# A change to a kernel

A Trainium2 kernel in raw Bass. Each change is traced through the code before it is run; then its result is given, and at the end why.

## The inputs

From the reference program:

~~~python
D_MODEL = 1024
BATCH = 1
SEQ = 4096
DEPTH = 1
DEC_BATCH = 1
DEC_SEQ = 64
PAST_LEN = 4096
CHUNK = 64
RET_HEADS = 4
RET_DK = D_MODEL // 8
RET_DV = D_MODEL // 8
RET_WIDTH = RET_HEADS * RET_DV
ATT_HEAD_DIM = 64
ATT_Q_HEADS = (D_MODEL // 2) // ATT_HEAD_DIM
ATT_KV_HEADS = 2
ATT_GROUP = ATT_Q_HEADS // ATT_KV_HEADS
ATT_WIDTH = ATT_Q_HEADS * ATT_HEAD_DIM
WINDOW = 128
MIX_WIDTH = RET_WIDTH + ATT_WIDTH
IN_WIDTH = (2 * RET_HEADS * RET_DK + RET_HEADS * RET_DV + RET_WIDTH
            + ATT_WIDTH + 2 * ATT_KV_HEADS * ATT_HEAD_DIM + ATT_WIDTH)
ROPE_BASE = 10000.0
NORM_EPS = 1e-6
GN_EPS = 1e-5
kernel_name = "hymba_retention_swa_sink_stream_step"
_drawn_inputs = setup_inputs
def setup_inputs(seed: int = 0) -> dict:
    key = jax.random.key(seed)
    ks = jax.random.split(key, 16)
    f = jnp.float32
    D = D_MODEL
    x_prompt = jax.random.normal(ks[0], (BATCH, SEQ, D), f)
    x_sample = jax.random.normal(ks[1], (DEC_BATCH, DEC_SEQ, D), f)
    c_prompt = jax.random.normal(ks[2], (BATCH, D), f)
    c_sample = jax.random.normal(ks[3], (DEC_BATCH, D), f)
    state_ret = 0.5 * jax.random.normal(ks[4], (DEPTH, DEC_BATCH, RET_HEADS, RET_DK, RET_DV), f)
    cache_k = jax.random.normal(ks[5], (DEPTH, DEC_BATCH, WINDOW, ATT_KV_HEADS, ATT_HEAD_DIM), f)
    cache_v = jax.random.normal(ks[6], (DEPTH, DEC_BATCH, WINDOW, ATT_KV_HEADS, ATT_HEAD_DIM), f)
    norm_g = 1.0 + 0.02 * jax.random.normal(ks[7], (DEPTH, D), f)
    w_ada = 0.5 * jax.random.normal(ks[8], (DEPTH, D, 3 * D), f) * D ** -0.5
    b_ada = 0.01 * jax.random.normal(ks[9], (DEPTH, 3 * D), f)
    w_in = jax.random.normal(ks[10], (DEPTH, D, IN_WIDTH), f) * D ** -0.5
    sink = 0.5 * jax.random.normal(ks[11], (DEPTH, ATT_Q_HEADS), f)
    w_out = jax.random.normal(ks[12], (DEPTH, MIX_WIDTH, D), f) * MIX_WIDTH ** -0.5
    final_g = 1.0 + 0.02 * jax.random.normal(ks[13], (D,), f)
    return {"x_prompt": x_prompt, "x_sample": x_sample, "c_prompt": c_prompt, "c_sample": c_sample,
            "state_ret": state_ret, "cache_k": cache_k, "cache_v": cache_v,
            "norm_g": norm_g, "w_ada": w_ada, "b_ada": b_ada, "w_in": w_in, "sink": sink,
            "w_out": w_out, "final_g": final_g}
def setup_inputs(seed=0):
    import zlib
    import numpy as np
    out = dict(_drawn_inputs(seed))
    spreads = {}
    factors = {'sink': 38.765, 'final_g': 7.524}
    for name, (base, spread) in spreads.items():
        noise = np.random.default_rng([zlib.crc32(name.encode()), seed]).standard_normal(out[name].shape)
        drawn = base * np.exp(spread * noise) if base else spread * noise
        out[name] = __import__('jax').numpy.asarray(drawn.astype(out[name].dtype))
    for name, factor in factors.items():
        out[name] = (out[name] * factor).astype(out[name].dtype)
    return out
~~~

## The kernel

This version passes the check below. Parts that the changes do not touch are left out, as marked.

~~~python
import itertools
from contextlib import ExitStack
import concourse.bass as bass
from concourse import mybir
F32 = mybir.dt.float32
F32R = mybir.dt.float32r
ALU = mybir.AluOpType
ACT = mybir.ActivationFunctionType
P = 128
D = 1024
KC = D // P
SEQ = 4096
NT = SEQ // P
SAMPLE = NT
HALF = P // 2
COLS = 512
RH = 4
DK = 128
HD = 64
# ... lines 20 to 22 left out
KV = 256
# ... lines 24 to 28 left out
def build_program(nc, x_prompt, x_sample, c_prompt, c_sample, state_ret, cache_k, cache_v, norm_g, w_ada,
# ... lines 30 to 34 left out
    with ctx:
# ... lines 36 to 55 left out
        zero = small[:, 25:26]
# ... lines 57 to 98 left out
        aqk_row = sb("aqk_row", [P, 4, 160])
        aqk_f = sb("aqk_f", [P, 4, 5, 32])
        aq_h = sb("aq_h", [P, 4, P], F32R)
        aq_l = sb("aq_l", [P, 4, P], F32R)
        ak_h = sb("ak_h", [P, 3, P], F32R)
        ak_l = sb("ak_l", [P, 3, P], F32R)
        v_rows = [sb(f"v_row{u}", [P, P]) for u in range(2)]
        v_prev = sb("v_prev", [P, P])
        a_gates = [sb(f"a_gate{u}", [P, COLS]) for u in range(2)]
        g_t = sb("g_t", [P, 4, 4, 32])
        yr_in = sb("yr_in", [P, COLS])
        yr_f = sb("yr_f", [P, 4, P])
        o_part = yr_f[:, :, :].rearrange("p k r -> p (k r)")
        yh = sb("yh", [P, KC, P], F32R)
        yl = sb("yl", [P, KC, P], F32R)
        out_gate = sb("out_gate", [P, D])
# ... lines 115 to 118 left out
        old_keys_t = old_k[:, 1]
        tiny_b = sb("tiny_b", [P, 80])
        neg_sink = tiny_b[:, 0:8]
# ... lines 122 to 124 left out
        sums = tiny_b[:, 32:56].rearrange("p (n s) -> p n s", s=3)
        den = tiny_b[:, 56:64]
        rden = tiny_b[:, 64:72]
        sinks = tiny_b[:, 72:80]
        xts = [xt0, xt1]
# ... lines 130 to 132 left out
        bank = [ctx.enter_context(nc.psum_tensor(f"bank{i}", [P, COLS], F32)) for i in range(8)]
# ... lines 134 to 136 left out
        qv_b, kg_b, out0_b, out1_b = bank[0:4]
# ... lines 138 to 140 left out
        c_tanh, c_ready, const_set, ada_used, mod_rows_out, mod_transposed, mod_ready = (
            sem(n) for n in ("c_tanh", "c_ready", "const_set", "ada_used", "mod_rows_out",
                             "mod_transposed", "mod_ready"))
        w_hi_done, w_lo_done, gate_rows, gate_stored, b_rows_loaded = (
            sem(n) for n in ("w_hi_done", "w_lo_done", "gate_rows", "gate_stored", "b_rows_loaded"))
# ... lines 146 to 159 left out
        fixed_loaded, out_tab_loaded, last_yr_loaded, hb_loaded, yr_loaded, cache_loaded, newer_loaded, older_v_loaded, kv_out = (
            sem(n) for n in ("fixed_loaded", "out_tab_loaded", "last_yr_loaded", "hb_loaded", "yr_loaded", "cache_loaded", "newer_loaded",
                             "older_v_loaded", "kv_out"))
        xb_loaded = [sem(f"xb{u}_loaded") for u in range(2)]
        y_stored = [sem(f"y{u}_stored") for u in range(2)]
        b_set, b_split, bh_hi, zb_ready = (sem(n) for n in ("b_set", "b_split", "bh_hi", "zb_ready"))
        kv_done, aq_done, qk_turned, qk_hi, qk_lo, v_shifted, old_turned = (
            sem(n) for n in ("kv_done", "aq_done", "qk_turned", "qk_hi", "qk_lo", "v_shifted", "old_turned"))
        aqk_stored, aqk_loaded, g_stored, g_loaded = (
            sem(n) for n in ("aqk_stored", "aqk_loaded", "g_stored", "g_loaded"))
        p_stored = [sem(f"p{half}_stored") for half in range(2)]
        p_loaded = [sem(f"p{half}_loaded") for half in range(2)]
        sb_ready, max_done, bias_done, sarg_done, exp_done, pt_done, pv_ready = (
            sem(n) for n in ("sb_ready", "max_done", "bias_done", "sarg_done", "exp_done", "pt_done", "pv_ready"))
        ag_tanh, ag_done, den_done, rden_done, gate_scaled, gate_turned, ya_done, ya_hi, ya_lo = (
            sem(n) for n in ("ag_tanh", "ag_done", "den_done", "rden_done", "gate_scaled", "gate_turned", "ya_done",
                             "ya_hi", "ya_lo"))
# ... lines 177 to 180 left out
        yr_hi, yr_split, o0_ready, o1_ready, o0_read, o1_read, x0_added, x1_added = (
            sem(n) for n in ("yr_hi", "yr_split", "o0_ready", "o1_ready", "o0_read", "o1_read", "x0_added", "x1_added"))
# ... lines 183 to 185 left out
        def wait(eng, s, value):
            if not (isinstance(value, int) and value <= 0):
                eng.wait_ge(s, value)
# ... lines 189 to 192 left out
        def heads(ap, n=RH):
            return ap.rearrange("p (h d) -> p h d", h=n)
# ... lines 195 to 215 left out
        split_pieces = [n for n, p in enumerate(pieces) if p[0] in ("w", "kv")]
# ... lines 217 to 258 left out
        def phase_tiles(eng, slot, last, lead=1):
# ... lines 260 to 266 left out
        def key_rows(rows):
            return aqk_row[rows, :, P:P + 32]
        def by_blocks(ap):
            return ap.rearrange("p (j e c) -> p e j c", j=4, e=2)
        def blocked(ap):
            return ap.rearrange("p (e j c) -> p e j c", e=2, j=4)
        def h_of(i, t):
            return (yh, yl) if static(i) and t == 1 else (hh0, hl0)
        def y_of(i, t):
            return (hh0, hl0) if static(i) and t == SAMPLE else (yh, yl)
        def key_slots(ak, u):
            return ak[:, 0:3:2, :] if u else ak[:, 1:2, :]
        def window(ak, rows, u, c):
            first = P * u + HALF * c
            return ak[rows, :, :].rearrange("p s r -> p (s r)")[:, first:first + 3 * HALF]
        def pair_of(aq, half):
            return aq[:, 2 * half:2 * half + 2, :].rearrange("p c (t l r) -> p (c t) l r", t=2, l=2)
        def quarter(cols, b):
            return cols[32 * b:32 * (b + 1)]
# ... lines 286 to 295 stand in the diff
            return static(i) and t in (0, SAMPLE)
        @block.sync
        def _(sp):
# ... lines 299 to 405 left out
            def aqk_out(i, u):
                t = 2 * i + u
                wait(sp, kv_done, t + 1)
                wait(sp, aq_done, t + 1)
                if static(i) and t == SAMPLE:
                    sp.wait_ge(newer_loaded, 32)
                store_blocks(aqk_dram[t], aqk_row, aqk_stored)
                if static(i) and t in (NT - 1, SAMPLE):
                    k_new, v_new = (k_prompt, v_prompt) if t == NT - 1 else (k_sample, v_sample)
                    sp.dma_start(k_new.rearrange("p (b c) -> p b c", b=4), key_rows(slice(0, P))).then_inc(kv_out, 16)
                    sp.dma_start(v_new, v_rows[u][:, :]).then_inc(kv_out, 16)
            def aqk_in(i, u):
                t = 2 * i + u
                wait(sp, aqk_stored, 4 * 16 * (t + 1))
                if static(i) and t in (NT - 1, SAMPLE):
                    sp.wait_ge(kv_out, 32 * (t - NT + 2))
                sp.dma_start(aqk_row[:, :, :].rearrange("p b n -> p (b n)"), aqk_dram[t]).then_inc(aqk_loaded, 16)
# ... lines 423 to 433 left out
            sp.dma_start(out_gate[:, :], gate_dram[0:1, :].partition_broadcast(P)).then_inc(out_tab_loaded, 16)
            sp.dma_start(fin_g[:, :], final_g.partition_broadcast(P)).then_inc(out_tab_loaded, 16)
            load_blocks(yr_in, yr_dram[0], yr_loaded)
            def slot_b(i, u):
                t = 2 * i + u
# ... lines 439 to 444 stand in the diff
                if static(i) and t == SAMPLE:
                    sp.wait_ge(qk_turned, t)
                    sp.dma_start(key_rows(slice(0, HALF)), cache_k[HALF:P, :].rearrange("p (b c) -> p b c", b=4)
                                 ).then_inc(newer_loaded, 16)
                    sp.wait_ge(v_shifted, t - 1)
                    sp.dma_start(v_rows[u][0:HALF, :], cache_v[HALF:P, :]).then_inc(newer_loaded, 16)
                if static(i) and t == SAMPLE + 1:
# ... lines 452 to 469 stand in the diff
                    sp.dma_start(out_gate[:, :], gate_dram[1:2, :].partition_broadcast(P)).then_inc(out_tab_loaded, 16)
                if not static(i) or t >= 3:
                    wait(sp, fin_done, t - 2)
                    if static(i) and t - 3 == SAMPLE:
                        sp.dma_start(y_sample, xts[1 - u][HALF:P, :]).then_inc(y_stored[1 - u], 16)
# ... lines 475 to 504 left out
        def _(pool):
# ... lines 506 to 539 left out
            def slot_b(i, u):
                t = 2 * i + u
                if not static(i) or t >= 3:
# ... lines 543 to 546 left out
                    nc.gpsimd.tensor_tensor(meansq, meansq, norm_eps, ALU.add).then_inc(fmean_done, 1)
                    wait(pool, fmean_done, t - 2)
                    nc.gpsimd.tensor_tensor(rstd, meansq, neg_half[:, 0:1], ALU.pow).then_inc(frstd_done, 1)
                if static(i) and t == SAMPLE + 1:
                    pool.wait_ge(y_stored[0], 16 * (NT // 2))
                    nc.gpsimd.memset(xt0[0:HALF, :], 0.0).then_inc(b_set, 1)
                if not static(i) or 1 <= t < SAMPLE:
                    wait(pool, pv_ready, t)
                    nc.gpsimd.tensor_tensor(v_prev[:, :], v_rows[1 - u][:, :], zero.to_broadcast([P, P]),
                                            ALU.add).then_inc(v_shifted, 1)
            phase_tiles(pool, slot_b, SAMPLE + 3, lead=2)
        @block.scalar
        def _(act):
            act.wait_ge(c_loaded, 48)
            nc.scalar.activation(c_th, c_in, ACT.Tanh, scale=0.5).then_inc(c_tanh, 1)
# ... lines 562 to 568 left out
            def modulate(i, u, sample=False, chunks=range(KC)):
# ... lines 570 to 579 left out
                for k in chunks:
# ... lines 581 to 585 left out
                    last = nc.scalar.activation(hf[:, k, lo:P], src, ACT.Identity, bias=h_shift[:, k, c:c + 1],
                                                scale=h_scale[:, k, c:c + 1])
                last.then_inc(h_done, 1)
            def split_hb(i, u):
                t = 2 * i + u
                wait(act, hb_loaded, 16 * (t + 1))
                if static(i) and t == 0:
                    act.wait_ge(za_ready, 4 * (SAMPLE + 1))
# ... lines 594 to 600 stand in the diff
                front = not static(i) or t <= SAMPLE
                back = not static(i) or t >= 1
# ... lines 603 to 642 left out
            def softmax(i, u, half):
# ... lines 644 to 648 left out
                for g in range(2):
                    scores_g = s_banks[2 * half + g]
                    for c in range(2):
                        m = 4 * half + 2 * g + c
                        whole, part = 2 * c * P, P + c * HALF
                        nc.scalar.activation(p_out[:, :, g, 2 * c, :],
                                             scores_g[:, whole:whole + P].rearrange("p (b c) -> p b c", b=4), ACT.Exp,
                                             bias=s_bias[:, m:m + 1], scale=SCORE_SCALE, accum_out=sums[:, m, 0:1])
                        nc.scalar.activation(p_out[:, 2 * c:2 * c + 2, g, 1, :],
                                             scores_g[:, part:part + HALF].rearrange("p (b c) -> p b c", b=2), ACT.Exp,
                                             bias=s_bias[:, m:m + 1], scale=SCORE_SCALE, accum_out=sums[:, m, 1:2])
# ... lines 660 to 684 stand in the diff
                    wait(act, x0_added, t - 2)
                    wait(act, fsum_done, t - 3)
                    nc.scalar.activation(squares[:, 0:COLS], xr[:, 0:COLS], ACT.Square, scale=D ** -0.5, accum_out=ssq[:, 0:1]).then_inc(fsq0_done, 1)
                    wait(act, x1_added, t - 2)
                    wait(act, fsq0_done, t - 2)
                    nc.scalar.activation(squares[:, COLS:D], xr[:, COLS:D], ACT.Square, scale=D ** -0.5, accum_out=ssq[:, 1:2]).then_inc(fsq_done, 1)
                if ending:
                    softmax(*prev, 0)
                    softmax(*prev, 1)
# ... lines 694 to 741 stand in the diff
            V = nc.vector
            dve.wait_ge(c_tanh, 1)
# ... lines 744 to 765 left out
            def split_hb(i, u):
                t = 2 * i + u
                wait(dve, bh_hi, t + 1)
                V.tensor_tensor(h_of(i, t)[1][:, :, :], hf[:, :, :], h_of(i, t)[0][:, :, :].bitcast(F32),
                                ALU.subtract).then_inc(b_split, 1)
# ... lines 771 to 780 left out
            def slot(i, u):
                t = 2 * i + u
                front = not static(i) or t <= SAMPLE
                back = not static(i) or t >= 1
# ... lines 785 to 810 left out
                if back:
# ... lines 812 to 820 left out
                    for h in range(RH):
                        cols = slice(h * DK, (h + 1) * DK)
# ... lines 823 to 910 left out
            front = slice(0, KC // 2)
# ... lines 912 to 915 left out
            back = slice(KC // 2, KC)
# ... lines 917 to 927 left out
            def row_max(i, u, half):
# ... lines 929 to 949 left out
            def turn_p(i, u, half):
                t = 2 * i + u
                wait(dve, p_loaded[half], 16 * (t + 1))
                wait(dve, pv_ready, t)
                V.transpose(s_row[:, half].rearrange("p b n -> p (b n)"),
                            p_in[:, half].rearrange("p b n -> p (b n)")).then_inc(pt_done, 1)
            def split_yr(i, u):
# ... lines 957 to 971 left out
                y_hi, y_lo = y_of(i, t)
                if static(i) and t in (0, SAMPLE):
                    dve.wait_ge(zb_ready, 3 * 2 if t == 0 else 3 * (SAMPLE + 1))
                else:
                    wait(dve, o1_ready, t)
# ... lines 977 to 982 stand in the diff
                mid = not static(i) or 1 <= t <= SAMPLE + 1
# ... lines 984 to 1015 stand in the diff
                    wait(dve, frstd_done, t - 2)
                    V.scalar_tensor_tensor(xts[1 - u][:, :], xts[1 - u][:, :], rstd, fin_g[:, :], ALU.mult, ALU.mult).then_inc(fin_done, 1)
# ... lines 1018 to 1047 stand in the diff
                    split_hb(*nxt)
                if mid:
                    turn_p(*prev, 1)
                if static(i) and t == 0:
                    for n in range(B_OUT_LATE, len(pieces)):
                        split_lo(dve, n)
                if static(i) and t == NT - 1:
# ... lines 1055 to 1104 stand in the diff
            mm = nc.tensor.matmul
            def dense(out, xh, xl, weights, part=(0, 1, 2), chunks=range(KC), first=True, last=True):
                w_hi, w_lo = weights
                passes = [(xh, w_hi), (xh, w_lo), (xl, w_hi)]
                for n in part:
                    a, b = passes[n]
                    for k in chunks:
                        ins = mm(out, a[:, k, :], b[:, k, :], start=first and n == part[0] and k == chunks[0],
                                 stop=last and n == part[-1] and k == chunks[-1])
                return ins
            def group(g):
                return wh[:, g], wl[:, g]
# ... lines 1117 to 1136 left out
            def dense_first(out, g):
# ... lines 1138 to 1154 left out
                pe.wait_ge(w_lo_done, 2 * g + 2)
                return dense(out, hh0, hl0, group(g), part=(1,), first=False)
            def dense_kv(i, u):
                t = 2 * i + u
                wait(pe, b_split, t + 1)
# ... lines 1160 to 1165 stand in the diff
            def slot(i, u):
                t = 2 * i + u
                front = not static(i) or t <= SAMPLE
                back = not static(i) or t >= 1
                first = static(i) and t == 0
# ... lines 1171 to 1227 left out
                if front:
                    wait(pe, zk_read, t + 1)
                    early, late = ((0, 2), (1,)) if first else ((0, 1), (2,))
# ... lines 1231 to 1253 left out
            def scores(i, u):
                t = 2 * i + u
                if static(i) and t == 0:
                    pe.wait_ge(b_set, 2)
                wait(pe, qk_hi, t + 1)
                wait(pe, qk_lo, t + 1)
                for half in range(2):
                    wait(pe, exp_done, 2 * (t - 1) + half + 1)
                    for c in range(2):
                        for n, (q, k) in enumerate(((aq_h, ak_h), (aq_h, ak_l), (aq_l, ak_h))):
                            for g in range(2):
                                rows = slice(g * HD, (g + 1) * HD)
                                last = mm(s_banks[2 * half + g][:, c * 3 * HALF:(c + 1) * 3 * HALF],
                                          q[rows, 2 * half + c, :],
                                          window(k, rows, u, c), start=n == 0, stop=n == 2, tile_position=(g * HD, 0))
                    last.then_inc(sb_ready, 1)
            def weigh(i, u):
                t = 2 * i + u
                if static(i) and t == SAMPLE:
                    pe.wait_ge(older_v_loaded, 32)
                    pe.wait_ge(newer_loaded, 32)
                else:
                    wait(pe, v_shifted, t)
                wait(pe, kv_done, t + 1)
                wait(pe, ag_done, SAMPLE + 1 if static(i) and t == NT - 1 else t + 1)
                wait(pe, o0_read, t)
                wait(pe, pt_done, 2 * t + 2)
                p_t = s_row[:, :, :, :].rearrange("p h i (g k r) -> p (h i) g k r", g=2, k=3)
                for c in range(2):
                    v = v_rows[u] if c else v_prev
                    for g in range(2):
                        cols = slice(g * HD, (g + 1) * HD)
                        mm(weighed(i, t, c)[cols, :], v[:, cols], p_t[:, :, g, 2 * c, :], start=True, stop=False,
                           tile_position=(0, g * HD))
                for g in range(2):
                    cols = slice(g * HD, (g + 1) * HD)
                    for c in range(2):
                        rows = slice(c * HALF, (c + 1) * HALF)
                        v = v_prev if c else v_rows[u]
# ... lines 1293 to 1322 stand in the diff
                        wait(pe, ya_hi, t - 1)
                        wait(pe, ya_lo, t - 1)
                        wait(pe, o0_read, t - 2)
                        dense(out0_b[:, :], *y, group(2)).then_inc(o0_ready, 1)
                        wait(pe, o1_read, t - 2)
# ... lines 1328 to 1333 left out
                    else:
                        wait(pe, o0_read, t - 2)
                        dense(out0_b[:, :], *y, group(2), chunks=range(4), last=False)
                        wait(pe, o1_read, t - 2)
                        dense(out1_b[:, :], *y, group(3), chunks=range(4), last=False)
                        wait(pe, ya_hi, t - 1)
# ... lines 1340 to 1346 stand in the diff
                    weigh(*prev)
            phase_tiles(pe, slot_b, SAMPLE + 2, lead=2)
def tables():
# ... lines 1350 to 1396 left out
~~~

## The check

Each version is built for the chip and then run in the instruction-level simulator with its race detector on. The run must end, and the outputs must be finite and agree with the reference within bounds. A version can fail by a data race, a semaphore race, a deadlock, NaN or inf, wrong values, a read of memory that it has not written, or a refusal by the build. The simulator fills memory that was never written with NaN and refuses most reads of bytes that still belong to an earlier tile.

## Change 1, to the kernel above

~~~diff
--- before.py
+++ after.py
@@ -286,10 +286,10 @@
         def queries_f(half):
             return aqk_f[:, :, 2 * half:2 * half + 2, :]
         def weighed(i, t, c):
-            second = kg_b if static(i) and t >= NT - 1 else out0_b
+            second = kg_b if static(i) and (t == 0 or t >= NT - 1) else out0_b
             return (second if c else qv_b)[:, 0:KV]
         def ag_bank(i, t):
-            return out0_b if static(i) and t == 0 else kg_b
+            return (out0_b, out1_b)[t] if static(i) and t <= 1 else kg_b
         def static(i):
             return isinstance(i, int)
         def pe_turns(i, t):
@@ -439,6 +439,7 @@
                 front = not static(i) or 1 <= t <= SAMPLE
                 mid = not static(i) or 1 <= t <= SAMPLE + 1
                 prev = (i + (u - 1) // 2, (u + 1) % 2)
+                starting = static(i) and t in (1, 2)
                 if not static(i) or 1 <= t < SAMPLE:
                     wait(sp, b_split, t + 1)
                     sp.dma_start(hf[:, :, :].rearrange("p k r -> p (k r)"), h_dram[t + 1]).then_inc(hb_loaded, 16)
@@ -452,18 +453,21 @@
                     sp.wait_ge(pv_ready, t - 1)
                     for again in range(2):
                         sp.dma_start(v_prev[HALF * again:HALF * (again + 1), :], cache_v[0:HALF, :]).then_inc(older_v_loaded, 16)
+                if starting:
+                    aqk_out(i, u)
+                    aqk_in(i, u)
                 if mid:
                     for half in range(2):
                         wait(sp, exp_done, 2 * (t - 1) + half + 1)
                         store_blocks(p_dram[2 * (t - 1) + half], p_in[:, half], p_stored[half])
                     p_back(*prev, 0)
-                if front:
+                if front and not starting:
                     aqk_out(i, u)
                 if mid:
                     p_back(*prev, 1)
                     wait(sp, gate_scaled, t)
                     store_blocks(g_dram[t - 1], a_gates[1 - u][:, :].rearrange("p (b n) -> p b n", b=4), g_stored)
-                if front:
+                if front and not starting:
                     aqk_in(i, u)
                 if static(i) and t == SAMPLE + 2:
                     sp.wait_ge(o1_read, NT)
@@ -594,7 +598,7 @@
                 if static(i) and t == 1:
                     act.wait_ge(out_ready, SAMPLE + 1)
                 else:
-                    wait(act, zb_ready, 3 * t)
+                    wait(act, zb_ready, 3 if static(i) and t == 2 else 3 * t)
                 nc.scalar.activation(h_of(i, t)[0][:, :, :], hf[:, :, :], ACT.Copy).then_inc(bh_hi, 1)
             def slot(i, u):
                 t = 2 * i + u
@@ -660,25 +664,74 @@
                 wait(act, sarg_done, n)
                 nc.scalar.activation(sums[:, 4 * half:4 * half + 4, 2], sink_arg[:, 4 * half:4 * half + 4],
                                      ACT.Exp).then_inc(exp_done, 1)
+            def kv_rows_out(i, u):
+                t = 2 * i + u
+                wait(act, zb_ready, 3 * t + 1)
+                wait(act, qk_turned, t)
+                wait(act, v_shifted, t - 1)
+                rows = slice(HALF if static(i) and t == SAMPLE else 0, P)
+                nc.scalar.activation(key_rows(rows), kg_b[rows, 0:P].rearrange("p (b c) -> p b c", b=4), ACT.Copy)
+                nc.scalar.activation(v_rows[u][rows, :], kg_b[rows, P:2 * P], ACT.Copy).then_inc(kv_done, 1)
+            def aq_rows_out(i, u):
+                t = 2 * i + u
+                wait(act, zb_ready, 3 * t + 2)
+                for g in range(2):
+                    last = nc.scalar.activation(aqk_row[:, 2 * g:2 * g + 2, 0:P].rearrange("p e (j c) -> p e j c", j=4),
+                                                by_blocks(qv_b[:, g * KV:(g + 1) * KV]), ACT.Copy)
+                last.then_inc(aq_done, 1)
+            def gate_tanh(i, u):
+                t = 2 * i + u
+                wait(act, zb_ready, 3 * t + 3)
+                wait(act, gate_turned, t - 1)
+                for g in range(2):
+                    cols = slice(g * KV, (g + 1) * KV)
+                    last = nc.scalar.activation(blocked(a_gates[u][:, cols]), by_blocks(ag_bank(i, t)[:, cols]), ACT.Tanh, scale=0.5)
+                last.then_inc(ag_tanh, 1)
+            def gated_hi(i, t):
+                wait(act, ya_done, t - 1)
+                if static(i) and t == 2:
+                    act.wait_ge(zb_ready, 3 * 2)
+                wait(act, o1_ready, t - 2)
+                nc.scalar.activation(y_of(i, t - 2)[0][:, 4:8, :].rearrange("p j (i r) -> p j i r", i=4),
+                                     g_t[:, :, :, :].rearrange("p i j r -> p j i r"), ACT.Copy).then_inc(ya_hi, 1)
+            def queries_hi(i, u):
+                t = 2 * i + u
+                wait(act, qk_turned, t + 1)
+                wait(act, sb_ready, 2 * t)
+                for half in range(2):
+                    nc.scalar.activation(pair_of(aq_h, half), queries_f(half), ACT.Copy)
+                if static(i) and t == SAMPLE:
+                    act.wait_ge(old_turned, 1)
+                    nc.scalar.activation(ak_h[:, 0, :], old_keys_t, ACT.Copy)
+                nc.scalar.activation(key_slots(ak_h, u).rearrange("p s (i r) -> p s i r", i=4),
+                                     aqk_f[:, :, 4, :].unsqueeze(1).to_broadcast([P, 1 + u, 4, 32]),
+                                     ACT.Copy).then_inc(qk_hi, 1)
+            def first_tiles():
+                split_hb(1, 0)
+                kv_rows_out(0, 1)
+                aq_rows_out(0, 1)
+                gate_tanh(0, 1)
+                softmax(0, 0, 0)
+                softmax(0, 0, 1)
+                queries_hi(0, 1)
+                kv_rows_out(1, 0)
+                aq_rows_out(1, 0)
+                softmax(0, 1, 0)
+                softmax(0, 1, 1)
+                gated_hi(1, 2)
+                gate_tanh(1, 0)
+                split_hb(1, 1)
+                queries_hi(1, 0)
             def slot_b(i, u):
                 t = 2 * i + u
                 front = not static(i) or t <= SAMPLE
                 mid = not static(i) or 1 <= t <= SAMPLE + 1
                 back = not static(i) or 2 <= t <= SAMPLE + 2
                 prev = (i + (u - 1) // 2, (u + 1) % 2)
-                def kv_rows_out():
-                    wait(act, zb_ready, 3 * t + 1)
-                    wait(act, qk_turned, t)
-                    wait(act, v_shifted, t - 1)
-                    rows = slice(HALF if static(i) and t == SAMPLE else 0, P)
-                    nc.scalar.activation(key_rows(rows), kg_b[rows, 0:P].rearrange("p (b c) -> p b c", b=4), ACT.Copy)
-                    nc.scalar.activation(v_rows[u][rows, :], kg_b[rows, P:2 * P], ACT.Copy).then_inc(kv_done, 1)
-                def aq_rows_out():
-                    wait(act, zb_ready, 3 * t + 2)
-                    for g in range(2):
-                        last = nc.scalar.activation(aqk_row[:, 2 * g:2 * g + 2, 0:P].rearrange("p e (j c) -> p e j c", j=4),
-                                                    by_blocks(qv_b[:, g * KV:(g + 1) * KV]), ACT.Copy)
-                    last.then_inc(aq_done, 1)
+                if static(i) and t in (1, 2):
+                    if t == 1:
+                        first_tiles()
+                    return
                 ending = static(i) and t == SAMPLE + 1
                 def squares_of_row():
                     xr = xts[1 - u]
@@ -694,48 +747,27 @@
                 elif not static(i) or t >= 3:
                     squares_of_row()
                 if back:
-                    wait(act, ya_done, t - 1)
-                    if static(i) and t == 2:
-                        act.wait_ge(zb_ready, 3 * 2)
-                    wait(act, o1_ready, t - 2)
-                    nc.scalar.activation(y_of(i, t - 2)[0][:, 4:8, :].rearrange("p j (i r) -> p j i r", i=4),
-                                         g_t[:, :, :, :].rearrange("p i j r -> p j i r"), ACT.Copy).then_inc(ya_hi, 1)
-                if static(i) and t == 1:
-                    kv_rows_out()
+                    gated_hi(i, t)
                 if ending:
                     squares_of_row()
                 elif mid:
                     softmax(*prev, 0)
-                if front and not (static(i) and t == 1):
-                    kv_rows_out()
+                if front:
+                    kv_rows_out(i, u)
                 if mid and not ending:
                     softmax(*prev, 1)
                 if front:
-                    aq_rows_out()
+                    aq_rows_out(i, u)
                     if static(i) and t == 0:
                         split_hb(0, 1)
-                    wait(act, zb_ready, 3 * t + 3)
-                    wait(act, gate_turned, t - 1)
-                    for g in range(2):
-                        cols = slice(g * KV, (g + 1) * KV)
-                        last = nc.scalar.activation(blocked(a_gates[u][:, cols]), by_blocks(ag_bank(i, t)[:, cols]), ACT.Tanh, scale=0.5)
-                    last.then_inc(ag_tanh, 1)
+                    gate_tanh(i, u)
                 if not static(i) or 2 <= t + 1 <= SAMPLE:
                     split_hb(i + (u + 1) // 2, (u + 1) % 2)
                 if static(i) and t == 0:
                     for n in range(B_OUT_LATE, len(pieces)):
                         split_hi(act, n)
                 if front:
-                    wait(act, qk_turned, t + 1)
-                    wait(act, sb_ready, 2 * t)
-                    for half in range(2):
-                        nc.scalar.activation(pair_of(aq_h, half), queries_f(half), ACT.Copy)
-                    if static(i) and t == SAMPLE:
-                        act.wait_ge(old_turned, 1)
-                        nc.scalar.activation(ak_h[:, 0, :], old_keys_t, ACT.Copy)
-                    nc.scalar.activation(key_slots(ak_h, u).rearrange("p s (i r) -> p s i r", i=4),
-                                         aqk_f[:, :, 4, :].unsqueeze(1).to_broadcast([P, 1 + u, 4, 32]),
-                                         ACT.Copy).then_inc(qk_hi, 1)
+                    queries_hi(i, u)
             phase_tiles(act, slot_b, SAMPLE + 3, lead=2)
         @block.vector
         def _(dve):
@@ -977,6 +1009,120 @@
                 V.tensor_copy(y_hi[:, 0:4, :], turned[:, :, :]).then_inc(yr_hi, 1)
                 wait(dve, yr_hi, t + 1)
                 V.tensor_tensor(y_lo[:, 0:4, :], turned[:, :, :], y_hi[:, 0:4, :].bitcast(F32), ALU.subtract).then_inc(yr_split, 1)
+            ya = g_t[:, :, :, :].rearrange("p i j r -> p j i r")
+            def gated(i, t):
+                wait(dve, pv_ready, t - 1)
+                wait(dve, gate_turned, t - 1)
+                for c in range(2):
+                    ya_c = g_t[:, 2 * c:2 * c + 2, :, :].rearrange("p t (h l) r -> p h t (l r)", h=2)
+                    last = V.tensor_tensor(ya_c, weighed(i, t - 2, c).rearrange("p (h t n) -> p h t n", h=2, t=2), ya_c, ALU.mult)
+                last.then_inc(ya_done, 1)
+            def gated_lo(i, t):
+                wait(dve, ya_hi, t - 1)
+                wait(dve, o1_ready, t - 2)
+                y_hi, y_lo = y_of(i, t - 2)
+                V.tensor_tensor(y_lo[:, 4:8, :].rearrange("p j (i r) -> p j i r", i=4), ya,
+                                y_hi[:, 4:8, :].rearrange("p j (i r) -> p j i r", i=4).bitcast(F32),
+                                ALU.subtract).then_inc(ya_lo, 1)
+            def scale_gate(t, u):
+                wait(dve, exp_done, 2 * t)
+                wait(dve, gate_scaled, t - 1)
+                V.tensor_reduce(den, sums, mybir.AxisListType.X, ALU.add).then_inc(den_done, 1)
+                wait(dve, den_done, t)
+                for c, b, l in itertools.product(range(2), repeat=3):
+                    last = V.reciprocal(quarter(rden, 2 * c + b).rearrange("p (h l g) -> p h l g", h=2, l=2)[:, :, l, :],
+                                        quarter(den, 2 * b + l).rearrange("p (h g c) -> p h g c", h=2, g=2)[:, :, :, c])
+                last.then_inc(rden_done, 1)
+                wait(dve, rden_done, t)
+                wait(dve, ag_done, t)
+                for b in range(4):
+                    ag = heads(a_gates[1 - u][:, b * P:(b + 1) * P], 4)
+                    r = rden.rearrange("p (j g) -> p g j", g=2)[:, b // 2, :].unsqueeze(2).to_broadcast([P, 4, 32])
+                    last = V.scalar_tensor_tensor(ag, ag, 0.5, r, ALU.mult, ALU.mult)
+                last.then_inc(gate_scaled, 1)
+            def gate_of(i, u):
+                t = 2 * i + u
+                wait(dve, ag_tanh, t + 1)
+                for b in range(4):
+                    ag = heads(a_gates[u][:, b * P:(b + 1) * P], 4)
+                    z = by_blocks(ag_bank(i, t)[:, (b // 2) * KV:(b // 2 + 1) * KV])[:, b % 2]
+                    last = V.scalar_tensor_tensor(ag, ag, 1.0, z, ALU.add, ALU.mult)
+                last.then_inc(ag_done, 1)
+            def turn_queries(t):
+                wait(dve, aqk_loaded, 16 * (t + 1))
+                wait(dve, qk_hi, t)
+                wait(dve, qk_lo, t)
+                V.transpose(aqk_f[:, :, :, :].rearrange("p i j r -> p (i j r)"),
+                            aqk_row[:, :, :].rearrange("p b n -> p (b n)")).then_inc(qk_turned, 1)
+            def queries_lo(i, u):
+                t = 2 * i + u
+                wait(dve, qk_hi, t + 1)
+                for half in range(2):
+                    V.tensor_tensor(pair_of(aq_l, half), queries_f(half), pair_of(aq_h, half).bitcast(F32), ALU.subtract)
+                if static(i) and t == SAMPLE:
+                    dve.wait_ge(old_turned, 1)
+                    V.tensor_tensor(ak_l[:, 0, :], old_keys_t, ak_h[:, 0, :].bitcast(F32), ALU.subtract)
+                V.tensor_tensor(key_slots(ak_l, u).rearrange("p s (i r) -> p s i r", i=4),
+                                aqk_f[:, :, 4, :].unsqueeze(1).to_broadcast([P, 1 + u, 4, 32]),
+                                key_slots(ak_h, u).rearrange("p s (i r) -> p s i r", i=4).bitcast(F32),
+                                ALU.subtract).then_inc(qk_lo, 1)
+            def turn_gate(t, u):
+                wait(dve, g_loaded, 16 * t)
+                wait(dve, ya_lo, t - 1)
+                wait(dve, ya_hi, t - 1)
+                V.transpose(g_t[:, :, :, :].rearrange("p i j r -> p (i j r)"), a_gates[1 - u][:, :]).then_inc(gate_turned, 1)
+            def first_out(i, u):
+                t = 2 * i + u
+                xr = xts[u]
+                wait(dve, o0_ready, t - 1)
+                wait(dve, x1_added, t - 2)
+                wait(dve, yr_split, t - 1)
+                V.tensor_tensor(o_part, out0_b[:, :], out_gate[:, 0:COLS], ALU.mult).then_inc(o0_read, 1)
+                wait(dve, xb_loaded[u], 16 * i)
+                wait(dve, o0_read, t - 1)
+                V.tensor_tensor(xr[:, 0:COLS], xr[:, 0:COLS], o_part, ALU.add).then_inc(x0_added, 1)
+            def second_out(i, u):
+                t = 2 * i + u
+                xr = xts[u]
+                wait(dve, o1_ready, t - 1)
+                wait(dve, x0_added, t - 1)
+                V.tensor_tensor(o_part, out1_b[:, :], out_gate[:, COLS:D], ALU.mult).then_inc(o1_read, 1)
+                wait(dve, o1_read, t - 1)
+                V.tensor_tensor(xr[:, COLS:D], xr[:, COLS:D], o_part, ALU.add).then_inc(x1_added, 1)
+            def first_tiles():
+                dve.wait_ge(fixed_loaded, 16)
+                for b in range(4):
+                    last = V.tensor_scalar(quarter(neg_sink, b).rearrange("p (h g c) -> p h g c", h=2, g=2),
+                                           quarter(sinks, b).rearrange("p (g h l) -> p h g l", g=2, h=2)
+                                           [:, :, :, b % 2:b % 2 + 1].to_broadcast([32, 2, 2, 2]), -1.0, None, ALU.mult)
+                last.then_inc(const_set, 1)
+                dve.wait_ge(const_set, 3)
+                split_hb(1, 0)
+                gate_of(0, 1)
+                row_max(0, 0, 0)
+                row_max(0, 0, 1)
+                split_yr(0, 0)
+                turn_queries(1)
+                scale_gate(1, 1)
+                queries_lo(0, 1)
+                turn_p(0, 0, 0)
+                row_max(0, 1, 0)
+                turn_p(0, 0, 1)
+                turn_gate(1, 1)
+                row_max(0, 1, 1)
+                gated(1, 2)
+                gated_lo(1, 2)
+                turn_queries(2)
+                scale_gate(2, 0)
+                gate_of(1, 0)
+                split_hb(1, 1)
+                queries_lo(1, 0)
+                dve.wait_ge(out_tab_loaded, 32)
+                first_out(1, 0)
+                second_out(1, 0)
+                turn_p(0, 1, 0)
+                turn_p(0, 1, 1)
+                turn_gate(2, 0)
             def slot_b(i, u):
                 t = 2 * i + u
                 front = not static(i) or t <= SAMPLE
@@ -984,32 +1130,17 @@
                 back = not static(i) or 2 <= t <= SAMPLE + 2
                 prev = (i + (u - 1) // 2, (u + 1) % 2)
                 nxt = (i + (u + 1) // 2, (u + 1) % 2)
-                ya = g_t[:, :, :, :].rearrange("p i j r -> p j i r")
-                if static(i) and t == 1:
-                    dve.wait_ge(fixed_loaded, 16)
-                    for b in range(4):
-                        last = V.tensor_scalar(quarter(neg_sink, b).rearrange("p (h g c) -> p h g c", h=2, g=2),
-                                               quarter(sinks, b).rearrange("p (g h l) -> p h g l", g=2, h=2)
-                                               [:, :, :, b % 2:b % 2 + 1].to_broadcast([32, 2, 2, 2]), -1.0, None, ALU.mult)
-                    last.then_inc(const_set, 1)
-                    dve.wait_ge(const_set, 3)
+                if static(i) and t in (1, 2):
+                    if t == 1:
+                        first_tiles()
+                    return
                 if back:
-                    wait(dve, pv_ready, t - 1)
-                    wait(dve, gate_turned, t - 1)
-                    for c in range(2):
-                        ya_c = g_t[:, 2 * c:2 * c + 2, :, :].rearrange("p t (h l) r -> p h t (l r)", h=2)
-                        last = V.tensor_tensor(ya_c, weighed(i, t - 2, c).rearrange("p (h t n) -> p h t n", h=2, t=2), ya_c, ALU.mult)
-                    last.then_inc(ya_done, 1)
+                    gated(i, t)
                 if mid and not (static(i) and t == SAMPLE + 1):
                     row_max(*prev, 0)
                     row_max(*prev, 1)
                 if back:
-                    wait(dve, ya_hi, t - 1)
-                    wait(dve, o1_ready, t - 2)
-                    y_hi, y_lo = y_of(i, t - 2)
-                    V.tensor_tensor(y_lo[:, 4:8, :].rearrange("p j (i r) -> p j i r", i=4), ya,
-                                    y_hi[:, 4:8, :].rearrange("p j (i r) -> p j i r", i=4).bitcast(F32),
-                                    ALU.subtract).then_inc(ya_lo, 1)
+                    gated_lo(i, t)
                 if static(i) and t == SAMPLE + 1:
                     split_yr(i + (u - 1) // 2, (u + 1) % 2)
                 if not static(i) or t >= 3:
@@ -1018,30 +1149,11 @@
                 if back and not (static(i) and t - 2 >= NT - 1):
                     split_yr(i - 1, u)
                 if mid:
-                    wait(dve, exp_done, 2 * t)
-                    wait(dve, gate_scaled, t - 1)
-                    V.tensor_reduce(den, sums, mybir.AxisListType.X, ALU.add).then_inc(den_done, 1)
-                    wait(dve, den_done, t)
-                    for c, b, l in itertools.product(range(2), repeat=3):
-                        last = V.reciprocal(quarter(rden, 2 * c + b).rearrange("p (h l g) -> p h l g", h=2, l=2)[:, :, l, :],
-                                            quarter(den, 2 * b + l).rearrange("p (h g c) -> p h g c", h=2, g=2)[:, :, :, c])
-                    last.then_inc(rden_done, 1)
-                    wait(dve, rden_done, t)
-                    wait(dve, ag_done, t)
-                    for b in range(4):
-                        ag = heads(a_gates[1 - u][:, b * P:(b + 1) * P], 4)
-                        r = rden.rearrange("p (j g) -> p g j", g=2)[:, b // 2, :].unsqueeze(2).to_broadcast([P, 4, 32])
-                        last = V.scalar_tensor_tensor(ag, ag, 0.5, r, ALU.mult, ALU.mult)
-                    last.then_inc(gate_scaled, 1)
+                    scale_gate(t, u)
                 if static(i) and t == 0:
                     split_hb(0, 1)
                 if front:
-                    wait(dve, ag_tanh, t + 1)
-                    for b in range(4):
-                        ag = heads(a_gates[u][:, b * P:(b + 1) * P], 4)
-                        z = by_blocks(ag_bank(i, t)[:, (b // 2) * KV:(b // 2 + 1) * KV])[:, b % 2]
-                        last = V.scalar_tensor_tensor(ag, ag, 1.0, z, ALU.add, ALU.mult)
-                    last.then_inc(ag_done, 1)
+                    gate_of(i, u)
                 if mid:
                     turn_p(*prev, 0)
                 if not static(i) or 2 <= t + 1 <= SAMPLE:
@@ -1055,50 +1167,19 @@
                     dve.wait_ge(cache_loaded, 8 * 16)
                     V.transpose(old_keys_t, old_keys).then_inc(old_turned, 1)
                 if front:
-                    wait(dve, aqk_loaded, 16 * (t + 1))
-                    wait(dve, qk_hi, t)
-                    wait(dve, qk_lo, t)
-                    V.transpose(aqk_f[:, :, :, :].rearrange("p i j r -> p (i j r)"),
-                                aqk_row[:, :, :].rearrange("p b n -> p (b n)")).then_inc(qk_turned, 1)
-                    wait(dve, qk_hi, t + 1)
-                    for half in range(2):
-                        V.tensor_tensor(pair_of(aq_l, half), queries_f(half), pair_of(aq_h, half).bitcast(F32), ALU.subtract)
-                    if static(i) and t == SAMPLE:
-                        dve.wait_ge(old_turned, 1)
-                        V.tensor_tensor(ak_l[:, 0, :], old_keys_t, ak_h[:, 0, :].bitcast(F32), ALU.subtract)
-                    V.tensor_tensor(key_slots(ak_l, u).rearrange("p s (i r) -> p s i r", i=4),
-                                    aqk_f[:, :, 4, :].unsqueeze(1).to_broadcast([P, 1 + u, 4, 32]),
-                                    key_slots(ak_h, u).rearrange("p s (i r) -> p s i r", i=4).bitcast(F32),
-                                    ALU.subtract).then_inc(qk_lo, 1)
-                def turn_gate():
-                    wait(dve, g_loaded, 16 * t)
-                    wait(dve, ya_lo, t - 1)
-                    wait(dve, ya_hi, t - 1)
-                    V.transpose(g_t[:, :, :, :].rearrange("p i j r -> p (i j r)"), a_gates[1 - u][:, :]).then_inc(gate_turned, 1)
-                if mid and not back:
-                    turn_gate()
+                    turn_queries(t)
+                    queries_lo(i, u)
                 if back:
-                    if static(i) and t in (2, SAMPLE + 2):
-                        dve.wait_ge(out_tab_loaded, 32 if t == 2 else 48)
-                    xr = xts[u]
-                    wait(dve, o0_ready, t - 1)
-                    wait(dve, x1_added, t - 2)
-                    wait(dve, yr_split, t - 1)
-                    V.tensor_tensor(o_part, out0_b[:, :], out_gate[:, 0:COLS], ALU.mult).then_inc(o0_read, 1)
-                    wait(dve, xb_loaded[u], 16 * i)
-                    wait(dve, o0_read, t - 1)
-                    V.tensor_tensor(xr[:, 0:COLS], xr[:, 0:COLS], o_part, ALU.add).then_inc(x0_added, 1)
+                    if static(i) and t == SAMPLE + 2:
+                        dve.wait_ge(out_tab_loaded, 48)
+                    first_out(i, u)
                     if static(i) and t == SAMPLE:
                         split_yr(i + (u - 1) // 2, (u + 1) % 2)
                     if mid and not (static(i) and t == SAMPLE + 1):
-                        turn_gate()
-                    wait(dve, o1_ready, t - 1)
-                    wait(dve, x0_added, t - 1)
-                    V.tensor_tensor(o_part, out1_b[:, :], out_gate[:, COLS:D], ALU.mult).then_inc(o1_read, 1)
-                    wait(dve, o1_read, t - 1)
-                    V.tensor_tensor(xr[:, COLS:D], xr[:, COLS:D], o_part, ALU.add).then_inc(x1_added, 1)
+                        turn_gate(t, u)
+                    second_out(i, u)
                     if static(i) and t == SAMPLE + 1:
-                        turn_gate()
+                        turn_gate(t, u)
             phase_tiles(dve, slot_b, SAMPLE + 3, lead=2)
         @block.tensor
         def _(pe):
@@ -1160,6 +1241,8 @@
                 if static(i) and t == 0:
                     pe.wait_ge(w_lo_done, split_no[B_KV] + 1)
                     pe.wait_ge(rg_done, SAMPLE + 1)
+                elif static(i) and t == 2:
+                    pe.wait_ge(kv_done, 2)
                 else:
                     wait(pe, ag_done, t)
                 dense(kg_b[:, 0:KV], *h_of(i, t), (wkvh, wkvl)).then_inc(zb_ready, 1)
@@ -1293,30 +1376,54 @@
                         last = mm(weighed(i, t, c)[cols, :], v[rows, cols], p_t[rows, :, g, 1, :], start=False, stop=True,
                                   tile_position=(c * HALF, g * HD))
                 last.then_inc(pv_ready, 1)
+            def first_tiles():
+                dense_kv(0, 1)
+                pe.wait_ge(aq_done, 1)
+                dense(qv_b[:, :], *h_of(0, 1), group(0)).then_inc(zb_ready, 1)
+                dense(ag_bank(0, 1)[:, :], *h_of(0, 1), group(1)).then_inc(zb_ready, 1)
+                scores(0, 0)
+                dense_kv(1, 0)
+                pe.wait_ge(aq_done, 2)
+                dense(qv_b[:, :], *h_of(1, 2), group(0)).then_inc(zb_ready, 1)
+                scores(0, 1)
+                y = y_of(1, 0)
+                pe.wait_ge(w_lo_done, len(split_pieces))
+                pe.wait_ge(yr_split, 1)
+                pe.wait_ge(ag_done, 2)
+                dense(out0_b[:, :], *y, group(2), chunks=range(4), last=False)
+                dense(out1_b[:, :], *y, group(3), chunks=range(4), last=False)
+                pe.wait_ge(aq_done, 3)
+                pe.wait_ge(kv_done, 3)
+                weigh(0, 0)
+                pe.wait_ge(ya_done, 1)
+                dense(kg_b[:, :], *h_of(1, 2), group(1)).then_inc(zb_ready, 1)
+                pe.wait_ge(ya_hi, 1)
+                pe.wait_ge(ya_lo, 1)
+                dense(out0_b[:, :], *y, group(2), chunks=range(4, 8), first=False).then_inc(o0_ready, 1)
+                dense(out1_b[:, :], *y, group(3), chunks=range(4, 8), first=False).then_inc(o1_ready, 1)
+                dense_kv(1, 1)
+                weigh(0, 1)
             def slot_b(i, u):
                 t = 2 * i + u
                 front = not static(i) or 1 <= t <= SAMPLE
                 mid = not static(i) or 1 <= t <= SAMPLE + 1
                 back = not static(i) or 2 <= t <= SAMPLE + 2
                 prev = (i + (u - 1) // 2, (u + 1) % 2)
-                early = static(i) and t in (1, 2)
-                if mid and not early and not (static(i) and t == SAMPLE + 1):
+                if static(i) and t in (1, 2):
+                    if t == 1:
+                        first_tiles()
+                    return
+                if mid and not (static(i) and t == SAMPLE + 1):
                     scores(*prev)
                 if front:
-                    dense_kv(i, u)
-                    if static(i) and t == 2:
-                        weigh(0, 0)
-                    if early:
-                        scores(*prev)
+                    if not (static(i) and t == 3):
+                        dense_kv(i, u)
                     wait(pe, ya_done, t - 1)
                     wait(pe, aq_done, t)
                     dense(qv_b[:, :], *h_of(i, t), group(0)).then_inc(zb_ready, 1)
                     wait(pe, kv_done, t + 1)
                     dense(kg_b[:, :], *h_of(i, t), group(1)).then_inc(zb_ready, 1)
                 if back:
-                    if static(i) and t == 2:
-                        pe.wait_ge(w_lo_done, len(split_pieces))
-                        pe.wait_ge(ag_done, 1)
                     y = y_of(i, t - 2)
                     wait(pe, yr_split, t - 1)
                     if not (static(i) and t > SAMPLE):
@@ -1340,7 +1447,7 @@
                         wait(pe, ya_lo, t - 1)
                         dense(out0_b[:, :], *y, group(2), chunks=range(4, 8), first=False).then_inc(o0_ready, 1)
                         dense(out1_b[:, :], *y, group(3), chunks=range(4, 8), first=False).then_inc(o1_ready, 1)
-                if mid and not (static(i) and t == 1):
+                if mid:
                     wait(pe, aq_done, t + 1 if front else t)
                     if not front:
                         wait(pe, ya_done, t - 1)
~~~

### Trace

1. The diff, in order.
- Helpers: `weighed` for t = 0 moves its second half to `kg_b`. `ag_bank` gives `out0_b` at t = 0 and `out1_b` at t = 1.
- Sync: for t in (1, 2), `aqk_out` and `aqk_in` move ahead of the p stores.
- Scalar `split_hb`: at t = 2 it waits for `zb_ready` 3 in place of 6.
- Scalar: the closures become functions, and `first_tiles` replaces slots 1 and 2.
- Vector: the same refactoring, with its own `first_tiles`. The removed `out_tab_loaded` 32 wait reappears there.
- Tensor: `dense_kv` at t = 2 waits for `kv_done` 2. `first_tiles` replaces slots 1 and 2 and also issues `dense_kv(1, 1)`. Slot 3 skips its own `dense_kv`.
- No buffer, shape or semaphore is new.

2. Does the earlier `split_hb(1, 0)` overwrite operands still in use? `h_of(1, 2)` is `hh0, hl0`. Tile 0 used that pair and tile 1 uses `yh, yl`. Tile 0's three products end at `zb_ready` 3, which is the wait given. `hf` comes through `hb_loaded` 48, whose load waits for `b_split` 2. The low part waits for `bh_hi` 3. This closes.

3. Does the `zb_ready` count keep its meaning? Tensor order in `first_tiles` is kv1 = 4, q1 = 5, gate1 = 6, kv2 = 7, q2 = 8, gate2 = 9, kv3 = 10. Slot 3 then adds q3 = 11 and gate3 = 12. Consumers ask for 3t+1, 3t+2 and 3t+3: kv_rows_out(0,1) 4, aq_rows_out(0,1) 5, gate_tanh(0,1) 6, then 7, 8, 9. The counts agree.

4. `yh` is overwritten with tile 0's mixed output while it also holds tile 1's operand. `split_yr(0, 0)` waits for `zb_ready` 6 (`3 * 2 if t == 0`), and `gated_hi(1, 2)` has the same wait. Gate1 is the last reader and makes the count 6, so that is covered.

5. The banks. `dense_kv(1, 0)` writes `kg_b` after `kv_done` 2, when Scalar has copied kv1 out. Gate1 lies in `out1_b`, so `kg_b` need not wait for it. q2 enters `qv_b` after `aq_done` 2. The partial sums in `out0_b` and `out1_b` start after `ag_done` 2, when Vector has read both gates. `weigh(0, 0)` then writes `qv_b` and `kg_b`. Those hold q2 and kv2, so Tensor first waits on `aq_done` 3 and `kv_done` 3. The bank accesses are guarded. Whether those guards can be met needs the counterpart engine's order.

6. Who makes `kv_done` 3? `kv_rows_out` increments it once per tile: slot 0 gives 1, `kv_rows_out(0, 1)` gives 2, `kv_rows_out(1, 0)` gives 3. Consumers such as `wait(sp, kv_done, t + 1)` agree with one per tile. The third call has t = 2 and waits for:
- `zb_ready` 7, which is kv2, issued before the Tensor wait, so it can be met;
- `qk_turned` 2, from Vector `turn_queries(1)`;
- `wait(act, v_shifted, t - 1)`, which is `v_shifted` 1.

`wait` skips only values at or below 0, so the last is a real wait.

7. Is `qk_turned` 2 reachable? `turn_queries(1)` needs `aqk_loaded` 32. That load is now issued before the p stores on the sync queue, after `kv_done` 2 and `aq_done` 2. Before it Vector runs `gate_of(0, 1)`, the `row_max` calls after scores(0,0), and `split_yr(0, 0)` after `zb_ready` 6. None depends on `weigh(0, 0)` in the printed lines. Scalar's `softmax(0, 0, ·)` and `queries_hi(0, 1)` precede its third kv copy and need `sb_ready` 2 and that transpose. The parts of `row_max` and `softmax` left out are not judged. This leg can complete.

8. Who makes `v_shifted` 1? The printed incrementer is GpSimd's `slot_b`: `if not static(i) or 1 <= t < SAMPLE: wait(pool, pv_ready, t)`, then the copy of `v_rows[1 - u]` into `v_prev` with `.then_inc(v_shifted, 1)`. At t = 1 that is a wait on `pv_ready` 1 followed by the copy of tile 0's rows. Could an unseen initial increment supply the 1? `weigh` waits for `v_shifted` t at tile t, and tile 1 needs exactly this first copy. An extra count would let tile 1 read the old `v_prev`, so the passing protocol has one per shift, starting at t = 1.

9. Who makes `pv_ready` 1? `weigh` ends with `last.then_inc(pv_ready, 1)`, so the first is `weigh(0, 0)`. In the new Tensor order:
`pe.wait_ge(kv_done, 3)` then `weigh(0, 0)`.
The chain is:
- Tensor waits for `kv_done` 3 before `weigh(0, 0)`;
- Scalar waits for `v_shifted` 1 before making `kv_done` 3;
- GpSimd waits for `pv_ready` 1 before making `v_shifted` 1;
- `pv_ready` 1 is made by `weigh(0, 0)`.

This is a closed ring.

10. Does another path break the ring? Each wait stands in its own engine's program order, and the Trainium skill's overview says that each engine has its own instruction stream and they synchronize only through semaphores. No other printed line raises `pv_ready`, and `weigh(0, 1)` comes later still. In the removed order, slot 2 ran `dense_kv(1, 0)` and then `weigh(0, 0)` directly. That `weigh` asked only for `kv_done` 1 (`wait(pe, kv_done, t + 1)`), so the shift could run and the third copy followed. The added wait comes from placing tile 0's second half in `kg_b`, where kv2 sits. The `v_shifted` wait is also needed, since `v_rows[0]` is what `weigh(0, 0)` and the shift read and what kv2 overwrites.

11. Could a race be met earlier? Before the ring closes, the new accesses are gate1 in `out1_b`, kv2, q2 and scores(0,1). The last waits on `qk_hi` 2, `qk_lo` 2 and `exp_done` 1 and 2. The key slots for u = 1 are written after `sb_ready` 2. On `aqk_row`, Scalar's third writer is itself stuck behind `v_shifted`. Sync stops at `aqk_out(1, 0)` on `kv_done` 3, and Vector stops no later than `gated(1, 2)` on `pv_ready` 1. No unordered pair shows in the printed lines.

12. Weighing: the ring in step 9 holds on every schedule and does not depend on data or timing. A race before it would need a left-out line and is only possible. The forecast is that Tensor, Scalar and GpSimd stop for ever around the first `weigh`.

Verdict before the run: it deadlocks (chance of passing: 3 in 100).

### Result

The version deadlocked.

~~~text
DeadlockException: Deadlock detected!
simulate(): machine quiescent with 15 timeline(s) still parked — deadlock:
  Core 0: PL waits for PE, PE waits for ACT, ACT waits for PL.
  The program has branches, so an instruction said to be still to come may never run.
  Core 0: PL is stuck at I-1325 (TensorTensor, kernel.py:559): pv_ready (Sem201) is 0 and must be >= 1. PE I-5840 (Matmult, kernel.py
~~~

## Trying a fix

Step 9 found this ring: PL's `pv_ready` 0, needing 1, is its GpSimd wait, and the message's PE-ACT-PL cycle is its chain. It is cut before PE's and ACT's counts. `weigh(0, 0)` must precede tile 2's copy, so kv2 and q2 must follow Vector's read of the product.

~~~diff
--- before.py
+++ after.py
@@ -1383,7 +1383,4 @@
                 dense(ag_bank(0, 1)[:, :], *h_of(0, 1), group(1)).then_inc(zb_ready, 1)
                 scores(0, 0)
-                dense_kv(1, 0)
-                pe.wait_ge(aq_done, 2)
-                dense(qv_b[:, :], *h_of(1, 2), group(0)).then_inc(zb_ready, 1)
                 scores(0, 1)
                 y = y_of(1, 0)
@@ -1393,8 +1390,11 @@
                 dense(out0_b[:, :], *y, group(2), chunks=range(4), last=False)
                 dense(out1_b[:, :], *y, group(3), chunks=range(4), last=False)
-                pe.wait_ge(aq_done, 3)
-                pe.wait_ge(kv_done, 3)
+                pe.wait_ge(aq_done, 2)
+                pe.wait_ge(kv_done, 2)
                 weigh(0, 0)
                 pe.wait_ge(ya_done, 1)
+                dense_kv(1, 0)
+                dense(qv_b[:, :], *h_of(1, 2), group(0)).then_inc(zb_ready, 1)
+                pe.wait_ge(kv_done, 3)
                 dense(kg_b[:, :], *h_of(1, 2), group(1)).then_inc(zb_ready, 1)
                 pe.wait_ge(ya_hi, 1)
@@ -1403,4 +1403,5 @@
                 dense(out1_b[:, :], *y, group(3), chunks=range(4, 8), first=False).then_inc(o1_ready, 1)
                 dense_kv(1, 1)
+                pe.wait_ge(aq_done, 3)
                 weigh(0, 1)
             def slot_b(i, u):
~~~

`weigh(0, 0)` now needs only tile 1's copies, so `pv_ready` 1, `v_shifted` 1 and `kv_done` 3 can follow in turn. The `zb_ready` order stays 7, 8, 9, and `aq_done` 3 guards q2 before `weigh(0, 1)`. The new risk is that kv2 waits for `ya_done` 1, which needs `g_loaded` 16; that load is left out and likely belongs to slot 1. A fault hidden behind the ring remains possible. Chance of passing: 77 in 100.

The patched version passed the check.

The pass confirms that the ring is gone; the patched version was not run on a chip. The fault is cured, at the price of early kv2 and q2. For kv2, "must follow Vector's read" holds only for these banks and with tile 2's copy reusing `v_rows[0]`: with tile 0's second half back in `out0_b`, kv2 could stay early if the partial sum there started only after that read (not run). For q2 it rests also on Scalar's order, in which `aq_rows_out(1, 0)` follows `kv_rows_out(1, 0)`. "needs only tile 1's copies" omits `pt_done` 2. The `g_loaded` remark guessed at left-out lines; the `aq_done` 3 hunk is unproven alone.

## Why change 1 failed

A signal cannot be awaited by work that must precede that signal's own producer. The rule rests on the Trainium skill's overview: each engine has its own instruction stream and they synchronize only through semaphores, so an instruction held behind an unmet wait does not raise its signal. Before the change `weigh(0, 0)` followed `dense_kv(1, 0)` directly and asked for no copy of kv2 or q2, so the shift could run. A chip would hang on the same waits (not run).

The trace in hindsight. The forecast was right, and step 9 decided it by closing the ring.

Step 9 is incomplete: it lists only `kv_done` 3, while `pe.wait_ge(aq_done, 3)` stands before it and is starved too, because `aq_rows_out(1, 0)` follows the blocked `kv_rows_out(1, 0)` on Scalar. So step 10 is short as well: besides kv2 in `kg_b`, q2 in `qv_b` closes the ring. Step 11's list of new accesses omits the partial sums in `out0_b` and `out1_b`, which also stand before these waits.

Step 3's starting count of 3 rests on left-out lines, as does step 7 for `row_max` and part of `softmax`. The deadlock settles step 8's doubt about an unseen first count. The patched version's pass does not show that the early kv2 and q2 of step 5 were safe, since it moves both behind `ya_done` 1.

To carry over. When a producer is moved behind new waits, follow each awaited count through the other engines' program order to see whether it depends on that producer's own signal, here through a buffer-reuse wait such as `v_shifted`.
